# A change to a kernel

A Trainium2 kernel in raw Bass. Each change is traced through the code before it is run; then its result is given, and at the end why.

## The inputs

From the reference program:

~~~python
D_MODEL = 1024
BATCH = 1
SEQ = 256
DEPTH = 2
HEAD_DIM = 64
N_ATTN_HEADS = 8
N_KV_HEADS = 2
GQA_GROUP = N_ATTN_HEADS // N_KV_HEADS
ATTN_WIDTH = N_ATTN_HEADS * HEAD_DIM
KV_WIDTH = N_KV_HEADS * HEAD_DIM
ROPE_DIM = HEAD_DIM // 4
ROPE_THETA = 500000.0
DILATED_PATTERNS = ((128, 1), (512, 4), (2048, 16))
ATTN_BLOCK = 128
SSM_HEAD_DIM = 64
SSM_HEADS = 16
SSM_INNER = SSM_HEADS * SSM_HEAD_DIM
SSM_GROUPS = 2
D_STATE = 128
CONV_WIDTH = 4
CHUNK = 128
CONV_CH = SSM_INNER + 2 * SSM_GROUPS * D_STATE
MIX_WIDTH = ATTN_WIDTH + SSM_INNER
Q_END = ATTN_WIDTH
K_END = Q_END + KV_WIDTH
V_END = K_END + KV_WIDTH
Z_END = V_END + SSM_INNER
XBC_END = Z_END + CONV_CH
IN_PROJ = XBC_END + SSM_HEADS
FFN_HIDDEN = ((8 * D_MODEL + 3 * 256 - 1) // (3 * 256)) * 256
EPS = 1e-5
DEPTH_2 = 4
N_HEADS = D_MODEL // HEAD_DIM
D_FF = 2816
NORM_EPS = 1e-6
N_MIXERS = 3
REL_BUCKETS = 32
REL_MAX_DIST = 1024
QBLK = 128
A_KV_HEADS = 2
A_WINDOW = 128
B_KV_GROUPS = 4
CMP_LEN = 32
def setup_inputs(seed=0):
    out = dict(first_inputs(seed))
    for name, value in second_inputs(seed + 1).items():
        if name != "x":
            out[name + "_2"] = value
    return out
def setup_inputs(seed=0):
    import zlib
    import numpy as np
    out = dict(_drawn_inputs(seed))
    spreads = {}
    factors = {}
    for name, (base, spread) in spreads.items():
        noise = np.random.default_rng([zlib.crc32(name.encode()), seed]).standard_normal(out[name].shape)
        drawn = base * np.exp(spread * noise) if base else spread * noise
        out[name] = __import__('jax').numpy.asarray(drawn.astype(out[name].dtype))
    for name, factor in factors.items():
        out[name] = (out[name] * factor).astype(out[name].dtype)
    return out
~~~

## The kernel

This version passes the check below. Parts that the changes do not touch are left out, as marked.

~~~python
import math
from contextlib import ExitStack
import numpy as np
import concourse.bass as bass
from concourse import mybir
F32 = mybir.dt.float32
F32R = mybir.dt.float32r
I32 = mybir.dt.int32
ALU = mybir.AluOpType
ACT = mybir.ActivationFunctionType
AX_X = mybir.AxisListType.X
P = 128
SEQ = 256
NT = SEQ // P
D = 1024
KT = D // P
# ... lines 17 to 38 left out
NCMP = (SEQ - CMP_LEN) // CMP_STRIDE + 1
# ... lines 40 to 122 left out
def build_block(nc, T, out, stages):
    a = b = units = pairs = proj = gains = dups = outs = pre = post = 0
    for k, s in enumerate(stages):
        s.k = k
        s.a0, s.b0, s.unit0, s.pair0, s.proj0 = a, b, units, pairs, proj
        s.gain0, s.dup0, s.out0, s.pre, s.post = gains, dups, outs, pre, post
        outs += s.kind != "final"
        pre += s.kind != "final"
# ... lines 131 to 140 left out
            dups += DUPS[s.kind]
    A_TOTAL, B_TOTAL = a, b
    ctx = ExitStack()
    with ctx:
        def sb(name, shape, dt=F32):
            return ctx.enter_context(nc.sbuf_tensor(name, shape, dt))
        def sem(name):
# ... lines 148 to 154 stand in the diff
        raw_b = sb("raw_b", [P, 2, SLOT_B])
        hi_b, lo_b = sb("hi_b", [P, 2, SLOT_B], F32R), sb("lo_b", [P, 2, SLOT_B], F32R)
        h_hi, h_lo = sb("h_hi", [P, 2, SEQ], F32R), sb("h_lo", [P, 2, SEQ], F32R)
        const = sb("const", [P, KEPT_COLS])
        cols = sb("cols", [P, 4, P])
        small = sb("small", [P, SMALL])
        arena = sb("arena", [P, 18432])
# ... lines 162 to 172 left out
        def ar(at, width):
            assert at + width <= 18432
            return arena[:, at:at + width]
# ... lines 176 to 178 left out
        qT2 = ar(9216, 2048).rearrange("p (u t) -> p u t", u=8)
        kT2 = ar(11264, 2048).rearrange("p (u t) -> p u t", u=8)
        v2 = ar(13312, 2048).rearrange("p (t d) -> p t d", t=NT)
        probs = [ar(at, 768).rearrange("p (h c) -> p h c", h=2) for at in (15360, 16128, 6144)]
        probT = ar(16896, 1536).rearrange("p (b c) -> p b c", b=2)
        junk = ar(16896, 1024)
# ... lines 185 to 190 stand in the diff
        kcd = ar(16384, 128).rearrange("p (g h n) -> p g h n", g=BG, h=2)
        vcb = ar(14912, 256).rearrange("p (g d) -> p g d", g=BG)
        gates = ar(15168, 96).rearrange("p (t c) -> p t c", t=NT)
        craw = ar(15360, 1024).rearrange("p (m u t) -> p m u t", m=2, u=2)
        zsh = ar(16896, 4 * 272).rearrange("p (g t) -> p g t", g=BG)
        zpos = [ar(6144, 1024), ar(7168, 1024)]
# ... lines 197 to 204 left out
        conv = ar(8192, CT * SEQ).rearrange("p (c t) -> p c t", c=CT)
# ... lines 206 to 244 left out
        ones = sm(128)
        hid2, cmx, cden, gexp = shared[:, 0:128], shared[:, 128:160], shared[:, 160:192], shared[:, 192:288]
        rtab = sm(16)
        acc = ctx.enter_context(nc.psum_tensor("acc", [P, 4, 512], F32))
        gu = ctx.enter_context(nc.psum_tensor("gu", [P, 2, 512], F32))
        tp = ctx.enter_context(nc.psum_tensor("tp", [P, 2, 512], F32))
        accx = acc[:, :, :].rearrange("p (t h) n -> p t (h n)", t=NT)
        a_full = [sem("a_full0"), sem("a_full1")]
        b_full = [sem("b_full0"), sem("b_full1")]
        a_hi, a_lo, a_used = sem("a_hi"), sem("a_lo"), sem("a_used")
        b_hi, b_lo, b_used = sem("b_hi"), sem("b_lo"), sem("b_used")
        x_ready = [sem("x_ready0"), sem("x_ready1")]
        loaded, cols_ps, rows_ps = sem("loaded"), sem("cols_ps"), sem("rows_ps")
        angles, setup_dve, setup_act, bias_row_ready = sem("angles"), sem("setup_dve"), sem("setup_act"), sem("bias_row_ready")
        scratch_out, scratch_in = sem("scratch_out"), sem("scratch_in")
        out_done, post_sq = sem("out_done"), sem("post_sq")
# ... lines 261 to 267 stand in the diff
        score_ready, soft_ready, exp_ready, rden_ready, prob_ready = sem("score_ready"), sem("soft_ready"), sem("exp_ready"), sem("rden_ready"), sem("prob_ready")
        pt_ready, pt_whole, pt_act, pt_dve = sem("pt_ready"), sem("pt_whole"), sem("pt_act"), sem("pt_dve")
        o_ready, o_hi, o_lo = sem("o_ready"), sem("o_hi"), sem("o_lo")
        rope_pe, rope_dve = sem("rope_pe"), sem("rope_dve")
        tap3, conved, silued = sem("tap3"), sem("conved"), sem("silued")
        x_turned, xs_act, xs_dve, bc_half, bc_out = sem("x_turned"), sem("xs_act"), sem("xs_dve"), sem("bc_half"), sem("bc_out")
        dt_neg, dt_exp, dt_one, dt_log, dt_done = sem("dt_neg"), sem("dt_exp"), sem("dt_one"), sem("dt_log"), sem("dt_done")
        cs_ps, cs_out, decays, xdec_ready = sem("cs_ps"), sem("cs_out"), sem("decays"), sem("xdec_ready")
        row_ps, seg_ready, seg_exp, m_ready = sem("row_ps"), sem("seg_ready"), sem("seg_exp"), sem("m_ready")
        state_ps, state_out, ydiag_ps, yoff_ps = sem("state_ps"), sem("state_out"), sem("ydiag_ps"), sem("yoff_ps")
        skip_ready, y_ready = sem("skip_ready"), sem("y_ready")
        zsh_clear, zsh_full, w2_full = sem("zsh_clear"), sem("zsh_full"), sem("w2_full")
        z_ready, z_hi, z_lo = sem("z_ready"), sem("z_hi"), sem("z_lo")
        cmp_hid, hid_turned, hid_out, hid_rep = sem("cmp_hid"), sem("hid_turned"), sem("hid_out"), sem("hid_rep")
        cmp_kv, ckv_out = sem("cmp_kv"), sem("ckv_out")
        cmp_s, cmp_sub, cmp_exp, cmp_p = sem("cmp_s"), sem("cmp_sub"), sem("cmp_exp"), sem("cmp_p")
        cmp_pt, cmp_pt_out = sem("cmp_pt"), sem("cmp_pt_out")
        flip_ready, flip_act, final_sq = sem("flip_ready"), sem("flip_act"), sem("final_sq")
        stored = sem("stored")
# ... lines 287 to 328 left out
        def hi_slot_a(act, n, width=256, par=None):
            par = n % 2 if par is None else par
            act.wait_ge(a_full[par], fills(n, par, 32))
            if not isinstance(n, int) or n >= 2:
                act.wait_ge(a_used, n - 1)
            nc.scalar.activation(a_view(hi_a, par)[:, :, 0:width], a_view(raw_a, par)[:, :, 0:width],
                                 ACT.Copy).then_inc(a_hi, 1)
# ... lines 336 to 344 left out
        def hi_slot_b(act, m, par):
# ... lines 346 to 348 left out
            nc.scalar.activation(hi_b[:, par, :], raw_b[:, par, :], ACT.Copy).then_inc(b_hi, 1)
# ... lines 350 to 357 left out
        turn_bank = acc[:, :, :].rearrange("p (t h) (k c) -> p t h k c", t=NT, k=4)
        turn_others = [gu[:, 0, :], gu[:, 1, :], tp[:, 0, :], tp[:, 1, :]]
        def turn_y_pe(pe, L):
            for tt in range(NT):
                pe.wait_ge(yn_ready, 2 * L + tt + 1)
                for kt in range(KT):
# ... lines 364 to 367 left out
        def turn_y_act(act, L, col):
            for q in range(4):
                act.wait_ge(yturned, 4 * L + q + 1)
                for e in range(2):
                    kt = 2 * q + e
                    ins = nc.scalar.activation(oT_hi[:, 4 + kt, :], turn_others[q][:, e * 256:(e + 1) * 256],
                                               ACT.Copy, scale=col(kt))
# ... lines 375 to 403 left out
        def keep_warm(n):
            for _ in range(n):
                nc.tensor.matmul(tp[:, 0, 0:P], ident, C("flip"), start=True, stop=True)
# ... lines 407 to 415 left out
        def pre_act(act, s):
            col = pre_col(s)
            for t in range(NT):
                for h in range(2):
                    act.wait_ge(turned, 4 * s.pre + 2 * t + h + 1)
                    if t == 0 and h == 0 and s.k == 0:
                        wait_x(act, s, 0, 0)
                    for kt in range(4 * h, 4 * h + 4):
                        ins = nc.scalar.activation(xT_hi[:, kt, t * P:(t + 1) * P], turn_bank[:, t, h, kt % 4, :],
                                                   ACT.Copy, scale=col(kt))
                    ins.then_inc(turn_hi, 1)
                square_x(act, s, t)
            if s.k and stages[s.k - 1].kind in ("A", "C"):
                ahead_a(hi_slot_a, act, s.a0 + 1)
        def square_x(act, s, t):
            wait_x(act, s, t, 1)
            act.drain()
            nc.scalar.activation(junk, x[:, t, :], ACT.Square, scale=D ** -0.5, accum_out=ssx[:, t:t + 1]).then_inc(sq_act, 1)
        def by_t(v):
            return v.rearrange("p (t c) -> p t c", t=NT)
        def rows_act(act, s):
            act.wait_ge(rb_ps, s.pre + 1)
            nc.scalar.activation(rb, tp[:, 1, 0:256], ACT.Copy).then_inc(rb_ready, 1)
        def pre_dve(dve, s):
            col = pre_col(s)
            for h in range(2):
                dve.wait_ge(turn_hi, 4 * s.pre + 2 + h + 1)
                for kt in range(4 * h, 4 * h + 4):
                    ins = nc.vector.scalar_tensor_tensor(by_t(xT_lo[:, kt, :]), turn_bank[:, :, h, kt % 4, :],
                                                         col(kt), by_t(xT_hi[:, kt, :].bitcast(F32)), ALU.mult, ALU.subtract)
                ins.then_inc(turn_lo, 1)
            dve.wait_ge(rstdx_ready, 2 * s.pre + 2)
            if s.kind == "B":
                nc.vector.tensor_scalar(nrstdx, rstdx, -1.0, None, ALU.mult)
            for t in range(NT):
                ins = nc.vector.tensor_scalar(diag[:, t, :], ident, rstdx[:, t:t + 1], None, ALU.mult)
            ins.then_inc(diag_ready, 1)
            if s.kind == "ffn":
                lo_slot_b(dve, s.b0, 0)
            ahead_a(lo_slot_a, dve, s.a0 + 1)
        def rows_pe(pe, s):
            pe.wait_ge(diag_ready, s.pre + 1)
            for t in range(NT):
                mm = nc.tensor.matmul(tp[:, 1, t * P:(t + 1) * P], ones, diag[:, t, :], start=True, stop=True)
            mm.then_inc(rb_ps, 1)
        def added_norm(s):
            return not (s.kind == "hybrid" or (s.kind == "ffn" and s.block == 1))
        def wait_out(eng, s, t, c):
            if 2 * t + c < 3:
                eng.wait_ge(out_done, 3 * s.out0 + 2 * t + c + 1)
            elif s.kind == "ffn":
                eng.wait_ge(b_used, s.b0 + FT)
            else:
                eng.wait_ge(a_used, s.a0 + KINDS[s.kind][1])
        def post_act(act, s):
# ... lines 471 to 473 left out
            for t in range(NT):
                for c in range(2):
                    wait_out(act, s, t, c)
                    nc.scalar.activation(junk[:, c * 512:(c + 1) * 512], acc[:, 2 * t + c, :], ACT.Square, scale=scale,
                                         accum_out=ssy[:, 2 * t + c:2 * t + c + 1]).then_inc(post_sq, 1)
                act.drain()
        def post_dve(dve, s):
            def half(v, t, c):
                return v[:, t, c * 512:(c + 1) * 512]
            if not added_norm(s):
                for t in range(NT):
                    for c in range(2):
                        wait_out(dve, s, t, c)
                        if s.kind == "ffn":
                            ins = nc.vector.scalar_tensor_tensor(half(x, t, c), acc[:, 2 * t + c, :], rstdx[:, t:t + 1], half(x, t, c),
                                                                 ALU.mult, ALU.add)
                        else:
                            ins = nc.vector.tensor_tensor(half(x, t, c), acc[:, 2 * t + c, :], half(x, t, c), ALU.add)
# ... lines 492 to 495 left out
            for t in range(NT):
                dve.wait_ge(post_sq, e + 2 * t + 1)
                nc.vector.tensor_tensor(half(xn, t, 0), acc[:, 2 * t, :], gain_b[:, 0:512], ALU.mult)
                dve.wait_ge(post_sq, e + 2 * t + 2)
                nc.vector.tensor_tensor(half(xn, t, 1), acc[:, 2 * t + 1, :], gain_b[:, 512:1024], ALU.mult)
                dve.wait_ge(rstdy_ready, 2 * s.post + t + 1)
                dve.drain()
# ... lines 503 to 509 stand in the diff
                        rows_pe(pe, s)
                    if part != 1:
                        pe.wait_ge((turn_hi, None, turn_lo)[part], (4 * s.pre + 2 + q + 1, None, 2 * s.pre + q + 1)[part])
# ... lines 513 to 540 stand in the diff
                for c in range(2):
                    for i, (l, w) in enumerate(((lhs_hi, w_hi), (lhs_hi, w_lo), (lhs_lo, w_hi))):
                        mm = nc.tensor.matmul(acc[:, 2 * t + c, :], l[:, t * P:(t + 1) * P], w[:, c * 512:(c + 1) * 512],
                                              start=(start and i == 0), stop=(stop and i == 2))
                    if stop and 2 * t + c < 3:
                        mm.then_inc(out_done, 1)
            return mm
        def ffn_out_pe(pe, m, pm, start=False, stop=False):
            pe.wait_ge(hid_lo, m + 1)
            pe.wait_ge(b_lo, m + 1)
            down_pe(h_hi[:, pm, :], h_lo[:, pm, :], hi_b[:, pm, :], lo_b[:, pm, :], start, stop).then_inc(b_used, 1)
# ... lines 552 to 564 left out
        def ffn_last_pe(pe, s):
            def bank_pe(pm, t, c, stop):
                w = slice(c * 512, (c + 1) * 512)
                for i, (l, r) in enumerate(((h_hi, hi_b), (h_hi, lo_b), (h_lo, hi_b))):
                    mm = nc.tensor.matmul(acc[:, 2 * t + c, :], l[:, pm, t * P:(t + 1) * P], r[:, pm, w],
# ... lines 570 to 572 left out
            pe.wait_ge(hid_lo, m + 1)
            pe.wait_ge(b_lo, m + 1)
            for t, c in ((0, 0), (0, 1), (1, 0)):
                bank_pe(0, t, c, False)
            pe.wait_ge(hid_lo, m + 2)
            pe.wait_ge(b_lo, m + 2)
            for c in range(2):
                bank_pe(1, 0, c, True).then_inc(out_done, 1)
            bank_pe(0, 1, 1, False).then_inc(b_used, 1)
# ... lines 582 to 590 stand in the diff
                act.wait_ge(b_used, m - 1)
            nc.scalar.activation(h_hi[:, pm, :], hh32[:, pm, :], ACT.Copy).then_inc(hid_hi, 1)
            if more_a:
                hi_slot_a(act, n + 2, par=pa)
# ... lines 595 to 607 stand in the diff
            if more_a and more_b:
                lo_slot_a(dve, n + 2, par=pa)
            if more_b:
                lo_slot_b(dve, m + 1, 1 - pm)
        def ffn_tiles(eng, s, tile):
            def pair(i, more_a, end):
                for e in range(2):
# ... lines 615 to 625 left out
        def ffn_dve(dve, s):
            pre_dve(dve, s)
            dve.wait_ge(rb_ready, s.pre + 1)
            ffn_tiles(dve, s, ffn_tile_dve)
            post_dve(dve, s)
        def ffn_sync(sp, s):
# ... lines 632 to 639 left out
            def tile(n, m, j, pa, pm):
# ... lines 641 to 647 left out
                sp.dma_start(raw_b[:, pm, :], down[bass.ds(j * P, P), :]).then_inc(b_full[pm], 16)
# ... lines 649 to 676 left out
        def proj_pe(pe, s, i):
            n, p, mode, width = s.a0 + i, s.proj0 + i, proj_modes(s)[i], slot_words(s, i)
            bank = gu[:, p % 2, :]
            w_hi, w_lo = a_view(hi_a, n), a_view(lo_a, n)
            jobs = []
            if mode == "f":
                jobs = [("f", e * 256, e * P, P) for e in range(2)]
            elif mode == "m":
                jobs = [("f", 0, 0, P)] + [("t", 256 + t * P, P, P, t) for t in range(NT)]
            else:
                jobs = [("t", t * 256, 0, width, t) for t in range(NT)]
            pe.wait_ge(a_lo, n + 1)
# ... lines 689 to 695 stand in the diff
                for kt in range(KT):
                    wh, wl = w_hi[:, kt, c0:c0 + w], w_lo[:, kt, c0:c0 + w]
                    first, last = kt == 0, kt == KT - 1
                    if job[0] == "f":
                        o = bank[:, o0:o0 + 256]
                        nc.tensor.matmul(o, wh, xT_hi[:, kt, :], start=first, stop=False)
                        nc.tensor.matmul(o, wh, xT_lo[:, kt, :], start=False, stop=False)
                        mm = nc.tensor.matmul(o, wl, xT_hi[:, kt, :], start=False, stop=last)
                    else:
                        o, t = bank[:, o0:o0 + w], job[4]
                        xh, xl = xT_hi[:, kt, t * P:(t + 1) * P], xT_lo[:, kt, t * P:(t + 1) * P]
# ... lines 707 to 709 left out
            mm.then_inc(a_used, 1)
        def proj_done(eng, p):
            eng.wait_ge(proj_out[p % 2], p // 2 + 1)
        def evacuate(eng, s, i, copy):
            n, p = s.a0 + i, s.proj0 + i
            eng.wait_ge(a_used, n + 1)
            copy(gu[:, p % 2, :]).then_inc(proj_out[p % 2], 1)
        def scaled(out, bank, rows=slice(0, P)):
            n = out.shape[1]
            return nc.vector.tensor_tensor(out, bank.rearrange("p (u t) -> p u t", u=n),
                                           rb[rows, :].unsqueeze(1).broadcast_to([out.shape[0], n, SEQ]), ALU.mult)
        def by_token(out, bank, func=ACT.Copy, factor=None):
# ... lines 722 to 724 left out
        def out_pe(pe, s, slots):
            n_out = OUT_SLOTS[s.kind]
            first = s.a0 + KINDS[s.kind][1] - n_out
            for r in slots:
# ... lines 729 to 734 left out
                if r == n_out - 1:
                    last_out_pe(s, n, r).then_inc(a_used, 1)
# ... lines 737 to 741 left out
                mm.then_inc(a_used, 1)
        def last_out_pe(s, n, r):
            for t in range(NT):
                for c in range(2):
                    for e in range(2):
# ... lines 747 to 749 left out
                        w_hi, w_lo = hi_a[:, n % 2, w], lo_a[:, n % 2, w]
                        for i, (l, w) in enumerate(((l_hi, w_hi), (l_hi, w_lo), (l_lo, w_hi))):
                            mm = nc.tensor.matmul(acc[:, 2 * t + c, :], l, w, start=False, stop=(e == 1 and i == 2))
# ... lines 753 to 778 left out
        def scores_pe(pe, s, w):
# ... lines 780 to 784 left out
            for hh in range(2):
                r = slice(64 * hh, 64 * hh + 64)
                bank = acc[:, 2 * (g % 2) + hh, :]
# ... lines 788 to 790 left out
        def turn_probs_pe(pe, s, w):
# ... lines 792 to 795 left out
            for hh in range(2):
                for t in range(NT):
                    mm = nc.tensor.transpose(gu[:, 0, hh * 256 + t * P:hh * 256 + (t + 1) * P],
# ... lines 799 to 802 left out
            for hh in range(2):
                mm = nc.tensor.transpose(gu[:, 1, hh * P:(hh + 1) * P], probs[g % 3][:, hh, 256:384], ident)
            mm.then_inc(pt_ready, 1)
        def values_pe(pe, s, w):
# ... lines 807 to 814 left out
            for hh, c in ((0, c0), (1, c1)):
                r = slice(64 * hh, 64 * hh + 64)
                bank = tp[r, o % 2, :]
# ... lines 818 to 858 left out
        def attention_act(act, s, steps):
            W, nb = n_units(s), branches(s)
            for k in steps:
                if 0 <= k - 2 < W:
                    g = s.unit0 + k - 2
                    act.wait_ge(pt_ready, 2 * split_units(s, k - 2) - 1)
                    nc.scalar.activation(probT[:, g % 2, 0:512], gu[:, 0, :], ACT.Copy).then_inc(pt_act, 1)
# ... lines 866 to 879 left out
                if 0 <= k - 2 < W and (k - 2) % nb == nb - 1:
# ... lines 881 to 883 left out
                    nc.scalar.activation(oT_hi[:, u, :], tp[:, o % 2, 0:256], ACT.Copy).then_inc(o_hi, 1)
        def soft_dve(dve, s, k):
# ... lines 886 to 888 left out
            nc.vector.scalar_tensor_tensor(prob, acc[:, 2 * b:2 * b + 2, 0:384], HD ** -0.5, unit(s, k)[4],
                                           ALU.mult, ALU.add)
            dve.drain()
            soft_max_dve(dve, s, k)
        def soft_max_dve(dve, s, k):
            g = s.unit0 + k
            b, prob = g % 2, probs[g % 3]
            if s.kind == "A":
                nc.vector.tensor_tensor(prob[:, :, 128:256], prob[:, :, 128:256],
                                        C("window").unsqueeze(1).broadcast_to([P, 2, P]), ALU.add)
# ... lines 899 to 902 left out
            if s.kind == "A":
# ... lines 904 to 908 left out
                ins = nc.vector.tensor_tensor(sarg[:, b, :].rearrange("p (h t) -> p h t", h=2), n4, sk, ALU.add)
            ins.then_inc(soft_ready, 1)
        def rden_dve(dve, s, w):
# ... lines 912 to 914 left out
            if s.kind == "A":
                nc.vector.tensor_tensor(den[:, b, :], den[:, b, :], esink[:, b, :], ALU.add)
# ... lines 917 to 934 left out
        def attention_dve(dve, s, steps):
            W, nb = n_units(s), branches(s)
            for k in steps:
# ... lines 938 to 941 left out
                if 0 <= k - 2 < W:
                    g = s.unit0 + k - 2
                    dve.wait_ge(pt_ready, 2 * split_units(s, k - 2))
                    nc.vector.tensor_copy(probT[:, g % 2, 512:768], gu[:, 1, 0:256]).then_inc(pt_dve, 1)
                if 0 <= k - 3 < W and (k - 3) % nb == nb - 1:
# ... lines 947 to 949 left out
                    nc.vector.tensor_tensor(oT_lo[:, u, :], tp[:, o % 2, 0:256], oT_hi[:, u, :].bitcast(F32),
# ... lines 951 to 959 left out
        def half_keys(kt, c, bank):
            low, high = slice(0, 64), slice(64, 128)
            nc.vector.tensor_tensor(kt[low, c, :], bank[low, 0:256], rb[low, :], ALU.mult)
            return nc.vector.tensor_tensor(kt[high, c + 1, :], bank[high, 0:256], rb[high, :], ALU.mult)
# ... lines 964 to 990 left out
        turn_flat = tp[:, :, :].rearrange("p b c -> p (b c)")[:, 0:768]
        def score_banks(s, w):
            late = s.kind == "A" and w >= 5
            return (gu[:, 0, :], gu[:, 1, :]) if late else (acc[:, 2 * (w % 2), :], acc[:, 2 * (w % 2) + 1, :])
# ... lines 995 to 1019 left out
        def woven_turn_pe(pe, s, w):
# ... lines 1021 to 1026 left out
            for hh in range(2):
                for t in range(NT):
                    nc.tensor.transpose(tp[:, 0, hh * 256 + t * P:hh * 256 + (t + 1) * P],
                                        probs[g % 3][:, hh, t * P:(t + 1) * P], ident)
            for hh in range(2):
                mm = nc.tensor.transpose(tp[:, 1, hh * P:(hh + 1) * P], probs[g % 3][:, hh, 256:384], ident)
            mm.then_inc(pt_whole, 1)
        def woven_values_pe(pe, s, w):
# ... lines 1035 to 1038 left out
            for hh, c in ((0, c0), (1, c1)):
                bank = tp[slice(64 * hh, 64 * hh + 64), 1, :]
# ... lines 1041 to 1053 left out
        def woven_proj_pe(pe, s, i):
            n, p, mode = s.a0 + i, s.proj0 + i, proj_modes(s)[i]
            bank = gu[:, p % 2, :]
            w_hi, w_lo = a_view(hi_a, n), a_view(lo_a, n)
            pe.wait_ge(a_lo, n + 1)
            proj_done(pe, p - 2)
            for e in range(2):
                o, half = bank[:, e * 256:(e + 1) * 256], slice(e * P, (e + 1) * P)
                for kt in range(KT):
                    first, last = kt == 0, kt == KT - 1
                    if kt == KT // 2:
                        middle_pe(pe, s, 2 * i + e)
                    if mode == "f":
                        wh, wl = w_hi[:, kt, half], w_lo[:, kt, half]
                        nc.tensor.matmul(o, wh, xT_hi[:, kt, :], start=first, stop=False)
                        nc.tensor.matmul(o, wh, xT_lo[:, kt, :], start=False, stop=False)
                        mm = nc.tensor.matmul(o, wl, xT_hi[:, kt, :], start=False, stop=last)
                    else:
                        xh, xl = xT_hi[:, kt, half], xT_lo[:, kt, half]
                        nc.tensor.matmul(o, xh, w_hi[:, kt, :], start=first, stop=False)
                        nc.tensor.matmul(o, xh, w_lo[:, kt, :], start=False, stop=False)
                        mm = nc.tensor.matmul(o, xl, w_hi[:, kt, :], start=False, stop=last)
                if e == 1:
                    mm.then_inc(a_used, 1)
                end_pe(pe, s, 2 * i + e)
        def woven_out_pe(pe, s, r):
# ... lines 1080 to 1085 left out
            for e in range(2):
                k = 2 * r + e
                for t in range(NT):
                    if t:
                        middle_pe(pe, s, 2 * i + e)
                    for c in range(2):
                        w = slice(e * D + c * 512, e * D + (c + 1) * 512)
                        l_hi, l_lo = oT_hi[:, k, t * P:(t + 1) * P], oT_lo[:, k, t * P:(t + 1) * P]
                        w_hi, w_lo = hi_a[:, n % 2, w], lo_a[:, n % 2, w]
                        nc.tensor.matmul(acc[:, 2 * t + c, :], l_hi, w_hi, start=(k == 0), stop=False)
                        nc.tensor.matmul(acc[:, 2 * t + c, :], l_hi, w_lo, start=False, stop=False)
                        mm = nc.tensor.matmul(acc[:, 2 * t + c, :], l_lo, w_hi, start=False, stop=False)
                if e == 1:
                    mm.then_inc(a_used, 1)
# ... lines 1100 to 1135 left out
        def turned_act(act, s, w):
            g = s.unit0 + w
            act.wait_ge(pt_whole, woven_units(s, w))
            nc.scalar.activation(probT[:, g % 2, :], turn_flat, ACT.Copy).then_inc(pt_act, 1)
        def values_act(act, s, w):
            act.wait_ge(o_ready, s.pair0 + w + 1)
            nc.scalar.activation(oT_hi[:, w, :], tp[:, 1, 256:512], ACT.Copy).then_inc(o_hi, 1)
# ... lines 1143 to 1154 left out
        def ahead_act(act, s, i):
            act.wait_ge(a_used, s.a0 + i + 1)
            ahead_a(hi_slot_a, act, s.a0 + i + 2)
        def ac_dve(dve, s):
# ... lines 1159 to 1161 left out
            dve.wait_ge(rb_ready, s.pre + 1)
# ... lines 1163 to 1178 left out
        def values_dve(dve, s, w):
            dve.wait_ge(o_hi, s.pair0 + w + 1)
            nc.vector.tensor_tensor(oT_lo[:, w, :], tp[:, 1, 256:512], oT_hi[:, w, :].bitcast(F32),
                                    ALU.subtract).then_inc(o_lo, 1)
        def woven_soft_dve(dve, s, w):
# ... lines 1184 to 1186 left out
            scores = gu[:, :, 0:384] if late else acc[:, 2 * (w % 2):2 * (w % 2) + 2, 0:384]
            dve.wait_ge(score_ready, g + 1)
            nc.vector.scalar_tensor_tensor(prob, scores, HD ** -0.5, unit(s, w)[4], ALU.mult, ALU.add)
# ... lines 1190 to 1212 left out
        def b_pe(pe, s):
# ... lines 1214 to 1217 left out
            for m in range(2):
                pe.wait_ge(z_lo, m + 1)
                for q in range(2):
                    n = s.a0 + 11 + 2 * m + q
                    pe.wait_ge(a_lo, n + 1)
                    for kk in range(8):
# ... lines 1224 to 1227 left out
                        for l, w in ((xh, wh), (xh, wl), (xl, wh)):
                            mm = nc.tensor.matmul(tp[0:64, m, 0:256], l, w, start=(j == 0 and l is xh and w is wh),
                                                  stop=(j == CJ - 1 and l is xl))
                    mm.then_inc(a_used, 1)
            for m in range(2):
                pe.wait_ge(cmp_hid, m + 1)
                for e in range(2):
                    mm = nc.tensor.transpose(acc[:, m, 64 * e:64 * e + 64], hidt[0:64, m, e * P:(e + 1) * P], ident[0:64, 0:64])
# ... lines 1236 to 1238 left out
            for e in range(2):
                mm = nc.tensor.matmul(gu[:, 0, 0:64], w2dup[:, 0, e, :], hid2[:, 64 * e:64 * e + 64],
# ... lines 1241 to 1244 left out
            for g in range(BG):
                for e in range(2):
                    mm = nc.tensor.matmul(gu[:, 1, g * HD:(g + 1) * HD], hr[:, e, g, :], w2dup[:, 1, e, 0:HD],
# ... lines 1248 to 1250 left out
            for t in range(NT):
                for u in range(8):
                    c = 256 * t + 32 * u
                    mm = nc.tensor.matmul(gu[:, 0, c:c + 32], qT2[:, u, t * P:(t + 1) * P], kcd[:, u // 2, :, :],
# ... lines 1255 to 1259 left out
            for g in range(BG):
                for t in range(NT):
                    mm = nc.tensor.transpose(tp[:, g // 2, 256 * (g % 2) + t * P:256 * (g % 2) + (t + 1) * P],
# ... lines 1263 to 1268 left out
        def b_act(act, s):
            pre_act(act, s)
            rows_act(act, s)
            for i in range(11):
# ... lines 1273 to 1280 left out
                if i in (3, 5):
                    m = (i - 3) // 2
                    act.wait_ge(z_ready, m + 1)
                    nc.scalar.activation(oT_hi[:, 4 * m:4 * m + 4, :], zpos[m].rearrange("p (k t) -> p k t", k=4), ACT.Copy)\
# ... lines 1285 to 1290 left out
            for m in range(2):
                for q in range(2):
                    ahead_a(hi_slot_a, act, s.a0 + 11 + 2 * m + q + 2)
                act.wait_ge(a_used, s.a0 + 13 + 2 * m)
                nc.scalar.activation(hidt[0:64, m, :], tp[0:64, m, 0:256], ACT.Gelu_apprx_tanh).then_inc(cmp_hid, 1)
            act.wait_ge(hid_turned, 1)
            nc.scalar.activation(hid2, acc[:, 0, 0:P], ACT.Copy).then_inc(hid_out, 1)
            act.wait_ge(cmp_kv, 1)
            for h in range(2):
                r = slice(64 * h, 64 * h + 64)
                ins = nc.scalar.activation(kcd[r, :, h, :], gu[r, 0, 0:64].rearrange("p (g n) -> p g n", g=BG), ACT.Copy)
            ins.then_inc(ckv_out, 1)
            act.wait_ge(cmp_kv, 2)
            nc.scalar.activation(vcb, gu[:, 1, 0:256].rearrange("p (g n) -> p g n", g=BG), ACT.Copy).then_inc(ckv_out, 1)
# ... lines 1305 to 1307 left out
            for q in range(2):
                act.wait_ge(cmp_pt, q + 1)
                nc.scalar.activation(pcT[:, 2 * q:2 * q + 2, :], tp[:, q, :].rearrange("p (g t) -> p g t", g=2),
                                     ACT.Copy).then_inc(cmp_pt_out, 1)
# ... lines 1312 to 1314 left out
        def b_dve(dve, s):
            pre_dve(dve, s)
            nc.vector.memset(kcd, 0.0)
            dve.wait_ge(rb_ready, s.pre + 1)
            nc.vector.memset(zsh, 0.0).then_inc(zsh_clear, 1)
            for i in range(11):
# ... lines 1321 to 1323 left out
                if i in (2, 4):
# ... lines 1325 to 1327 left out
                    for g in range(BG):
                        src = zsh[:, g, :].rearrange("p (n c) -> p c n", c=CMP_STRIDE)
                        for half in range(2):
                            pos = cols[:, 1, 48 + 16 * m + 8 * half:48 + 16 * m + 8 * half + 8].unsqueeze(2).broadcast_to([P, 8, 16])
                            ins = nc.vector.tensor_tensor(z4[:, 8 * half:8 * half + 8, g, :], src[:, 0:16:2, half:half + 16],
                                                          pos, ALU.add)
# ... lines 1334 to 1345 left out
            nc.vector.tensor_scalar(gexp, gexp, 1.0, None, ALU.add)
# ... lines 1347 to 1350 left out
            for e in range(2):
                for g in range(BG):
                    c = 64 * e + 16 * g
                    ins = nc.vector.tensor_copy(hr[:, e, g, :, 0:16], acc[:, 1, c:c + 16].unsqueeze(1).broadcast_to([P, 4, 16]))
# ... lines 1355 to 1359 left out
            for t in range(NT):
                nc.vector.scalar_tensor_tensor(p4[:, t, :, 0:16], gu[:, 0, 256 * t:256 * t + 256].rearrange("p (h c) -> p h c", h=NH),
                                               HD ** -0.5, C("cmpbias")[:, 16 * t:16 * t + 16].unsqueeze(1).broadcast_to([P, NH, 16]),
                                               ALU.mult, ALU.add)
# ... lines 1364 to 1376 left out
            for t in range(NT):
                nc.vector.tensor_reduce(dn[:, t, :].unsqueeze(2), p4[:, t, :, 0:16], AX_X, ALU.add)
# ... lines 1379 to 1392 left out
        def hybrid_pe(pe, s):
            L = s.layer
            pre_pe(pe, s)
            for i in range(14):
# ... lines 1397 to 1400 left out
                for r, after in HY_ROPES.values():
                    if i == after:
# ... lines 1403 to 1406 left out
                        nc.tensor.matmul(tp[:, r % 2, 0:(512 if r else 256)], C("rot"), src,
# ... lines 1408 to 1415 left out
        def ssd_early_pe(pe, s):
            L = s.layer
            pe.wait_ge(silued, 6 * L + 6)
            for g in range(SSM_GROUPS):
                nc.tensor.transpose(tp[:, 0, g * P:(g + 1) * P], conv[:, 8 + g, 0:P], ident)
            for c in range(NT):
                for g in range(SSM_GROUPS):
                    nc.tensor.matmul(tp[:, 1, (2 * c + g) * P:(2 * c + g + 1) * P], conv[:, 8 + g, c * P:(c + 1) * P],
# ... lines 1424 to 1427 left out
            nc.tensor.matmul(tp[:, 0, 288:304], ones, da[:, 0:16], start=True, stop=True).then_inc(cs_ps, 1)
# ... lines 1429 to 1467 left out
        def hybrid_act(act, s):
# ... lines 1469 to 1502 left out
            nc.scalar.activation(btok, tp[:, 0, 0:256].rearrange("p (g n) -> p g n", g=2), ACT.Copy).then_inc(bc_half, 1)
            nc.scalar.activation(cbT, tp[:, 1, :].rearrange("p (c g l) -> p c g l", c=2, g=2), ACT.Copy).then_inc(bc_out, 1)
# ... lines 1505 to 1509 left out
            nc.scalar.activation(xs[:, 0, :], gu[:, :, :].rearrange("p g n -> p (g n)"), ACT.Copy).then_inc(xs_act, 1)
            for c in range(NT):
# ... lines 1512 to 1515 left out
                if c == 0:
                    act.wait_ge(state_ps, L + 1)
                    nc.scalar.activation(st0, gu[:, :, :].rearrange("p g n -> p (g n)"), ACT.Copy).then_inc(state_out, 1)
# ... lines 1519 to 1528 left out
        def hybrid_dve(dve, s):
# ... lines 1530 to 1569 left out
            def softplus():
# ... lines 1571 to 1577 left out
                nc.vector.tensor_scalar(dt_w, dt_u, 1.0, None, ALU.add).then_inc(dt_one, 1)
# ... lines 1579 to 1596 left out
            dve.wait_ge(rb_ready, s.pre + 1)
# ... lines 1598 to 1625 left out
            for c in range(NT):
# ... lines 1627 to 1634 left out
                if c == 0:
                    nc.vector.tensor_copy(xs[:, 1, :], tp[:, :, :].rearrange("p g n -> p (g n)")).then_inc(xs_dve, 1)
# ... lines 1637 to 1642 left out
            for c in range(NT):
                dve.wait_ge(skip_ready, 2 * L + c + 1)
                dve.wait_ge(ydiag_ps, 2 * L + c + 1)
                banks = tp if c == 0 else acc[:, 0:2, :]
# ... lines 1647 to 1669 left out
        def pre_pool(pool, s):
            for t in range(NT):
                pool.wait_ge(sq_act, 2 * s.pre + t + 1)
# ... lines 1673 to 1707 left out
        def final_act(act, s):
# ... lines 1709 to 1712 left out
            for b in range(4, 8):
                act.wait_ge(flip_ready, b + 1)
                flip_out(lambda o, i: nc.scalar.activation(o, i, ACT.Copy), b).then_inc(flip_act, 1)
# ... lines 1716 to 1745 left out
        def setup_pe(pe):
# ... lines 1747 to 1750 left out
            nc.tensor.matmul(tp[0:NH, 1, 0:384], rtab[0:NBUCKET, :], C("bucket", NBUCKET), start=True, stop=True).then_inc(rows_ps, 1)
        def setup_dve_(dve):
# ... lines 1753 to 1779 left out
            nc.vector.tensor_tensor(bias_row[0:NH, :], tp[0:NH, 1, 0:384], C("future", NH), ALU.add).then_inc(bias_row_ready, 1)
# ... lines 1781 to 1853 left out
~~~

## The check

Each version is built for the chip and then run in the instruction-level simulator with its race detector on. The run must end, and the outputs must be finite and agree with the reference within bounds. A version can fail by a data race, a semaphore race, a deadlock, NaN or inf, wrong values, a read of memory that it has not written, or a refusal by the build. The simulator fills memory that was never written with NaN and refuses most reads of bytes that still belong to an earlier tile.

## Change 1, to the kernel above

~~~diff
--- before.py
+++ after.py
@@ -148,7 +148,8 @@
             return ctx.enter_context(nc.semaphore(name))
         x = sb("x", [P, NT, D])
         rb = sb("rb", [P, SEQ])[:, :]
-        xT_hi, xT_lo = sb("xT_hi", [P, KT, SEQ], F32R), sb("xT_lo", [P, KT, SEQ], F32R)
+        xT = sb("xT", [P, 2, KT, SEQ], F32R)
+        xT_hi, xT_lo = xT[:, 0, :, :], xT[:, 1, :, :]
         oT_hi, oT_lo = sb("oT_hi", [P, 12, SEQ], F32R), sb("oT_lo", [P, 12, SEQ], F32R)
         raw_a = sb("raw_a", [P, 2, SLOT])
         hi_a, lo_a = sb("hi_a", [P, 2, SLOT], F32R), sb("lo_a", [P, 2, SLOT], F32R)
@@ -185,6 +186,8 @@
         diag = ar(17920, 256).rearrange("p (t c) -> p t c", t=NT)
         gs = ar(16384, 512).rearrange("p (b t) -> p b t", b=2)
         sg = ar(15360, 512).rearrange("p (b t) -> p b t", b=2)
+        parts = ar(13312, 1024).rearrange("p (b e t) -> p b e t", b=2, e=2)
+        gate_sum = ar(14336, 256)
         hh32 = ar(15872, 512).rearrange("p (b t) -> p b t", b=2)
         v2b = ar(13312, 1024).rearrange("p (t d) -> p t d", t=NT)
         w2dup = ar(14336, 512).rearrange("p (m e d) -> p m e d", m=2, e=2)
@@ -261,7 +264,7 @@
         sq_act, diag_ready, rb_ps, rb_ready, rstd_ready, rstdx_ready, rstdy_ready, rstdf_ready = sem("sq_act"), sem("diag_ready"), sem("rb_ps"), sem("rb_ready"), sem("rstd_ready"), sem("rstdx_ready"), sem("rstdy_ready"), sem("rstdf_ready")
         ssm_sq, yn_ready, yturned, yturn_hi, yturn_lo = sem("ssm_sq"), sem("yn_ready"), sem("yturned"), sem("yturn_hi"), sem("yturn_lo")
         turned, turn_hi, turn_lo = sem("turned"), sem("turn_hi"), sem("turn_lo")
-        hid_scaled, hid_gate, hid_ready, hid_hi, hid_lo = sem("hid_scaled"), sem("hid_gate"), sem("hid_ready"), sem("hid_hi"), sem("hid_lo")
+        hid_part, hid_scaled, hid_gate, hid_ready, hid_hi, hid_lo = sem("hid_part"), sem("hid_scaled"), sem("hid_gate"), sem("hid_ready"), sem("hid_hi"), sem("hid_lo")
         gain_full = sem("gain_full")
         proj_out = [sem("proj_out0"), sem("proj_out1")]
         k_dup = sem("k_dup")
@@ -503,7 +506,7 @@
                 for c in range(2):
                     nc.vector.scalar_tensor_tensor(half(x, t, c), half(xn, t, c), rstdy[:, t:t + 1], half(x, t, c),
                                                    ALU.mult, ALU.add).then_inc(x_ready[t], 1)
-        def first_products(pe, s, bank, w_hi, w_lo):
+        def first_products(pe, s, target, w_hi, w_lo):
             for part in range(3):
                 for q in range(2):
                     if part == 2 and q == 1:
@@ -513,28 +516,29 @@
                     for kt in range(4 * q, 4 * q + 4):
                         for e in range(2):
                             w = (w_lo if part == 1 else w_hi)[:, kt, e * P:(e + 1) * P]
-                            mm = nc.tensor.matmul(bank[:, e * 256:(e + 1) * 256], w, (xT_lo if part == 2 else xT_hi)[:, kt, :],
-                                                  start=(part == 0 and e == 0 and kt == 0), stop=(part == 2 and e == 1 and kt == KT - 1))
+                            o, opens, closes = target(e, part)
+                            mm = nc.tensor.matmul(o, w, (xT_lo if part == 2 else xT_hi)[:, kt, :],
+                                                  start=(opens and part == 0 and kt == 0), stop=(closes and part == 2 and kt == KT - 1))
             return mm
         def ffn_in_pe(pe, s, n, m, pa, pm, first=False):
             pe.wait_ge(a_hi, n + 1)
             if not isinstance(m, int) or m >= 2:
                 pe.wait_ge(hid_ready, m - 1)
             w_hi, w_lo = a_view(hi_a, pa), a_view(lo_a, pa)
+            banks = (gu, tp)[pm]
             if first:
                 pe.wait_ge(a_lo, n + 1)
-                first_products(pe, s, gu[:, pm, :], w_hi, w_lo).then_inc(a_used, 1)
+                first_products(pe, s, lambda e, part: (banks[:, e, (part // 2) * 256:(part // 2 + 1) * 256], True, True), w_hi, w_lo)\
+                    .then_inc(a_used, 1)
                 return
             for e in range(2):
-                o = gu[:, pm, e * 256:(e + 1) * 256]
                 for kt in range(KT):
-                    w = w_hi[:, kt, e * P:(e + 1) * P]
-                    nc.tensor.matmul(o, w, xT_hi[:, kt, :], start=(kt == 0), stop=False)
-                    nc.tensor.matmul(o, w, xT_lo[:, kt, :], start=False, stop=False)
+                    nc.tensor.matmul(banks[:, e, :], w_hi[:, kt, e * P:(e + 1) * P], xT[:, :, kt, :], start=(kt == 0), stop=False)
                 if e == 0:
                     pe.wait_ge(a_lo, n + 1)
                 for kt in range(KT):
-                    mm = nc.tensor.matmul(o, w_lo[:, kt, e * P:(e + 1) * P], xT_hi[:, kt, :], start=False, stop=(kt == KT - 1))
+                    mm = nc.tensor.matmul(banks[:, e, 0:256], w_lo[:, kt, e * P:(e + 1) * P], xT_hi[:, kt, :], start=False,
+                                          stop=(kt == KT - 1))
             mm.then_inc(a_used, 1)
         def down_pe(lhs_hi, lhs_lo, w_hi, w_lo, start, stop):
             for t in range(NT):
@@ -582,9 +586,11 @@
             bank_pe(1, 1, 0, True).then_inc(out_done, 1)
             bank_pe(1, 1, 1, True).then_inc(b_used, 1)
         def ffn_tile_act(act, n, m, pa, pm, more_a, more_b):
-            act.wait_ge(hid_scaled, m + 1)
+            act.wait_ge(a_used, n + 1)
             if not isinstance(m, int) or m >= 2:
                 act.wait_ge(hid_ready, m - 1)
+            nc.scalar.activation(parts[:, pm, :, :], (gu, tp)[pm][:, :, 256:512], ACT.Copy).then_inc(hid_part, 1)
+            act.wait_ge(hid_scaled, m + 1)
             nc.scalar.activation(sg[:, pm, :], gs[:, pm, :], ACT.Silu).then_inc(hid_gate, 1)
             act.wait_ge(hid_ready, m + 1)
             if not isinstance(m, int) or m >= 2:
@@ -595,13 +601,18 @@
             if more_b:
                 hi_slot_b(act, m + 1, 1 - pm)
         def ffn_tile_dve(dve, n, m, pa, pm, more_a, more_b):
-            dve.wait_ge(a_used, n + 1)
-            nc.vector.tensor_tensor(gs[:, pm, :], gu[:, pm, 0:256], rb, ALU.mult).then_inc(hid_scaled, 1)
+            banks = (gu, tp)[pm]
+            dve.wait_ge(hid_part, m + 1)
+            nc.vector.tensor_tensor(gate_sum, banks[:, 0, 0:256], parts[:, pm, 0, :], ALU.add)
+            dve.drain()
+            nc.vector.tensor_tensor(gs[:, pm, :], gate_sum, rb, ALU.mult).then_inc(hid_scaled, 1)
+            nc.vector.tensor_tensor(parts[:, pm, 1, :], banks[:, 1, 0:256], parts[:, pm, 1, :], ALU.add)
+            dve.drain()
             dve.wait_ge(hid_gate, m + 1)
             if not isinstance(m, int) or m >= 2:
                 dve.wait_ge(hid_lo, m - 1)
                 dve.wait_ge(hid_hi, m - 1)
-            nc.vector.tensor_tensor(hh32[:, pm, :], sg[:, pm, :], gu[:, pm, 256:512], ALU.mult).then_inc(hid_ready, 1)
+            nc.vector.tensor_tensor(hh32[:, pm, :], sg[:, pm, :], parts[:, pm, 1, :], ALU.mult).then_inc(hid_ready, 1)
             dve.wait_ge(hid_hi, m + 1)
             nc.vector.tensor_tensor(h_lo[:, pm, :], hh32[:, pm, :], h_hi[:, pm, :].bitcast(F32), ALU.subtract)\
                 .then_inc(hid_lo, 1)
@@ -689,7 +700,7 @@
             if p >= 2:
                 proj_done(pe, p - 2)
             if i == 0:
-                first_products(pe, s, bank, w_hi, w_lo).then_inc(a_used, 1)
+                first_products(pe, s, lambda e, part: (bank[:, e * 256:(e + 1) * 256], e == 0, e == 1), w_hi, w_lo).then_inc(a_used, 1)
                 return
             for job in jobs:
                 o0, c0, w = job[1:4]
~~~

### Trace

1. The hunks, in order.
 - `xT` becomes one [P, 2, KT, SEQ] F32R tensor; `xT_hi` and `xT_lo` become views of it.
 - Arena views: `parts` at 13312–14336, `gate_sum` at 14336–14592.
 - Semaphore `hid_part` is added.
 - `first_products` takes `target(e, part)`, giving the output, an open flag and a close flag.
 - `ffn_in_pe` uses `(gu, tp)[pm]`: two banks per tile, with 512-column matmuls over `xT[:, :, kt, :]`.
 - `ffn_tile_act` waits on `a_used`, copies columns 256:512 of both banks to `parts`, then increments `hid_part`.
 - `ffn_tile_dve` adds the halves, with drains.
 - `proj_pe` passes a lambda for its old bank.

2. `xT`: is the operand legal? It is F32R, with steps of 2048 and 1 elements, giving 2×256 = 512 columns into one 2 KiB bank. The Trainium skill's PSUM page allows 512 fp32 per matmul. A multi-dimensional moving operand against a flat output also appears in `kcd[:, u // 2, :, :]` into `gu[:, 0, c:c + 32]`. Slices and bitcasts of the views keep their shapes. SBUF size does not change.

3. First tile, pm = 0: `target` gives `gu[:, e, 0:256]` for parts 0 and 1, and `gu[:, e, 256:512]` for part 2. Is a start missing on columns 256:512? At part 0, kt 0, `opens` is True for each e, so banks 0 and 1 each get one start. By the PSUM page that clears the written bits of the whole bank. Part 2's first matmul finds clear bits and overwrites; kt 1 to 7 add. Low columns hold w_hi·x_hi + w_lo·x_hi and high columns w_hi·x_lo, so the three products are present once each. The missing stop on low columns does not matter on hardware, since stop has no effect there.

4. Later tiles: e = 0, kt = 0 starts all 512 columns with w_hi against x_hi and x_lo. kt 1 to 7 accumulate; the w_lo products then add into 0:256 only. e = 1 opens the other bank. The sum is the same.

5. `proj_pe`: opens is `e == 0`, closes is `e == 1`. Start falls on part 0, e 0, kt 0 and stop on part 2, e 1, kt 7, exactly as the removed expression did.

6. Tile parity: FFN_HIDDEN = ((8192 + 767) // 768)·256 = 11·256 = 2816, so FT = 22, an even number. Each ffn stage begins on pm = 0 if b0 advances by 22. `pm` also indexes the Python list in `b_full[pm]`, so indexing the tuple `(gu, tp)` is sound.

7. Who orders a bank's reuse? PE for m waits `hid_ready` ≥ m−1, the completion of tile m−2's final multiply. On m = 2 that is 1, from tile 0. ACT's copy precedes `hid_part`, on which DVE waits before its two bank reads, and those precede `hid_ready`. Tile 21 uses `tp`, and tile 20 `gu`, under the same chain.

8. Do ACT and DVE meet in a bank? ACT waits `a_used` ≥ n+1, so PE has finished the tile. DVE waits `hid_part` ≥ m+1, so the copy has completed. ACT next reads `tp` only after `hid_ready` ≥ m+1, which follows DVE's reads of `gu`. PE meanwhile works in the other pair or in `acc`.

9. `parts[pm]`: ACT overwrites for m after `hid_ready` ≥ m−1, which follows DVE's last read of that slot. The in-place add has identical input and output patterns, then a drain, before the final multiply. `gate_sum` is written, drained, and read by DVE alone. The gate sum reaches `gs` before `hid_scaled`. Each add has one PSUM input and one SBUF input, which VectorE permits.

10. Deadlock? Tile 0: PE finishes, `a_used` rises, ACT posts `hid_part` = 1, DVE posts `hid_scaled` = 1, ACT posts `hid_gate` = 1, DVE posts `hid_ready` = 1. PE's tile 1 needs no `hid_ready`; tile 2 needs 1. ACT's added wait needs `a_hi` and `a_lo` for n+1. On steady trips `more_a` prepares slot n+2 during tile m, so slots are prepared before they are needed. No cycle appears.

11. `tp` is newly used by the ffn. Who else touches it there? `rows_pe`, inside the first tile, writes `tp[:, 1, 0:256]`, and `rows_act` reads it after `rb_ps`. Tile 1's e = 1 then starts bank `tp[:, 1]`. PE waits `a_hi` ≥ a0+2 and, before any e = 1 matmul, `a_lo` ≥ a0+2. There is no direct `rb_ready` wait. The e = 0 half writes `tp[:, 0]`, which `rows_act` does not read.

12. Does `a_lo` imply that `rows_act` is done? In `pre_dve`, `lo_slot_b(dve, s.b0, 0)` precedes `ahead_a(lo_slot_a, dve, s.a0 + 1)`. The low slot subtracts the high slot, which ACT makes in `hi_slot_b` and signals by `b_hi`. If ACT issues that copy after `rows_act`, then `b_hi`, `lo_slot_b` and `a_lo` put the read before PE's e = 1 write, ACT being strict FIFO. If ACT issues it before, nothing printed orders the pair and the detector would name a race. The body of `ffn_act`, and that of `lo_slot_b`, are left out, so this stays open.

13. `keep_warm` writes `tp[:, 0, 0:P]`. Its calls are not printed. A call before tile 1 or after `ffn_last_pe`'s waits on `hid_lo` would be harmless; one inside the loop is not shown.

14. Arena overlap: 13312–14592 also holds `v2`, `v2b` and the start of `w2dup`. `v2` and `v2b` belong to mixer stages that finish before the ffn's `x` is ready. `w2dup` is loaded by DMA, and any wait guarding that load is left out. The live ffn buffers `sg`, `hh32`, `gs`, `junk` and `diag` start at 15360 or above, past 14592.

15. Entry and exit: the first tile now takes `gu` bank 1 too. It follows `turn_hi`, which follows the finished previous stage through `x_ready`, so old reads of `gu` and `tp` are over. The following stage's `rows_pe` likewise comes after all tiles.

16. Weighing: arithmetic, written bits, bank reuse and handshakes close on printed lines. The riskiest access is tile 1's write of `tp[:, 1]` against `rows_act`; the line that may close it is `pe.wait_ge(a_lo, n + 1)` before e = 1, behind `lo_slot_b`. If that chain does not hold, a data race comes first. No printed line makes a failure certain, so the forecast leans narrowly to a pass.

Verdict before the run: it passes the check (chance of passing: 55 in 100).

### Result

The version failed with a data race.

~~~text
PsumBankConflict: PSUM bank conflict (core 0): PE WRITE(tp) and the earlier Activation READ(tp) both use PSUM bank 7, partitions 0-31, and nothing orders them: the earlier instruction is Activation instruction #146 and engine PE is only synchronized with Activation instructions through #145.
Prior Instruction I-1762 : ACT Activation wait:S[rb_ps]>=2 out=[dt.float32@rb_set:[[256, 128], [1, 256]]] in=[dt.float32@tp_set+512:[[1024, 128], [1, 256]], 0, 1, 0] func=ActivationFunctionType.Copy  update:S[rb_ready]++1
Current Instruction I-8635 :  PE Matmult out=[dt.float32@tp_set+512:[[1024, 128], [1, 512]]] in=[dt.float32r@xT_set:[[4096, 128], [2048, 2], [1, 256]], dt.float32r@hi_a_set+2176:[[4096, 128], [1, 128]]] start_tensor_calc=True stop_tensor_calc=False tile_size=(128, 128) tile_position=(0, 0) 
~~~

## Trying a fix

Step 12 left this open. I-1762 is the `rows_act` read, Activation #146; I-8635 is the 512-column write to `tp[:, 1]`, synchronized only through #145. `a_lo` therefore misses the read. PE must wait for `rb_ready` before e = 1; e = 0 uses another bank.

~~~diff
--- before.py
+++ after.py
@@ -537,4 +537,5 @@
                 if e == 0:
                     pe.wait_ge(a_lo, n + 1)
+                    pe.wait_ge(rb_ready, s.pre + 1)
                 for kt in range(KT):
                     mm = nc.tensor.matmul(banks[:, e, 0:256], w_lo[:, kt, e * P:(e + 1) * P], xT_hi[:, kt, :], start=False,
~~~

`rb_ready` reaches `s.pre + 1` when the copy of `tp[:, 1]` completes, so the conflicting write follows it. The copy needs only `rb_ps`, issued in the first tile, so no cycle is likely; later tiles find the count reached. The remaining risk is a second race: `gate_sum` shares bytes with `w2dup`, whose load is left out, and the arena views of the left-out lines are unknown. The outlook is favourable. Chance of passing: 77 in 100.

The patched version failed with a data race.

~~~text
RaceCondition: Single-core race (core 0)
WRITE(arena) without proper synchronization with prior op READ(arena) which is DVE instruction #1347, but this WRITE is only synchronized with DVE instructions through #1345. The current op is SDMA packets on HWDGE queue of SP (qSPDynamicHW) engines 0,1,2,3,4,5,6,7,8,9,10,11,12,13,14,15 (#451 on engine 0).
Prior Instruction I-5882 : DVE TensorTensor out=[dt.float32@arena_set+16640:[[18432, 128], [1, 256]]] in=[dt.float32@arena_set+14336:[[18432, 128], [1, 256]], dt.float32@rb_set:[[256, 128], [1, 256]]] op=AluOpType.mult  update:S[hid_scaled]++1
Current Instruction I-550 :  SP DMACopy out=[dt.float32@arena_set+14336:[[18432, 128], [128, 2], [1, 64]]] in=[dt.float32@in_b_cmp_w2_2_set:[[64, 128], [8192, 2], [1, 64]]] queue=qSPDynamicHW mode=Copy oob_is_err=True cce_op=AluOpType.bypass single_packet=False ant_dge_precooked=True  update:S[w2_full]+=16
~~~

### A second try, on top of the first

The first fault is gone: the `rb_ready` wait closed it, and another race shows. I-5882 is DVE #1347, the multiply that reads `gate_sum` at arena column 14336. I-550 is the SP load of `w2dup`, whose view starts at the same column; it is synchronized with DVE only through #1345. The load's lines are left out; it likely relies on bytes that were idle before the change. Placing `gate_sum` at 14336 set this off; step 14 had named the overlap. The sum needs space that the load does not touch. `gs[:, pm, :]` serves: it is written at the same point, ACT's earlier read of it precedes `hid_gate`, on which DVE waited, and the drain separates the add from the in-place multiply. `parts` ends at 14336, outside `w2dup`.

~~~diff
--- before.py
+++ after.py
@@ -188,5 +188,4 @@
         sg = ar(15360, 512).rearrange("p (b t) -> p b t", b=2)
         parts = ar(13312, 1024).rearrange("p (b e t) -> p b e t", b=2, e=2)
-        gate_sum = ar(14336, 256)
         hh32 = ar(15872, 512).rearrange("p (b t) -> p b t", b=2)
         v2b = ar(13312, 1024).rearrange("p (t d) -> p t d", t=NT)
@@ -605,7 +604,7 @@
             banks = (gu, tp)[pm]
             dve.wait_ge(hid_part, m + 1)
-            nc.vector.tensor_tensor(gate_sum, banks[:, 0, 0:256], parts[:, pm, 0, :], ALU.add)
-            dve.drain()
-            nc.vector.tensor_tensor(gs[:, pm, :], gate_sum, rb, ALU.mult).then_inc(hid_scaled, 1)
+            nc.vector.tensor_tensor(gs[:, pm, :], banks[:, 0, 0:256], parts[:, pm, 0, :], ALU.add)
+            dve.drain()
+            nc.vector.tensor_tensor(gs[:, pm, :], gs[:, pm, :], rb, ALU.mult).then_inc(hid_scaled, 1)
             nc.vector.tensor_tensor(parts[:, pm, 1, :], banks[:, 1, 0:256], parts[:, pm, 1, :], ALU.add)
             dve.drain()
~~~

With `gate_sum` gone, no ffn buffer named on a printed line lies in `w2dup`'s columns 14336 to 14848. The sum sits in `gs`, whose slot ACT has finished reading, and the in-place multiply uses identical patterns after a drain. No wait or count changes. The remaining risk is another early load into the columns of `parts`, from a view on a left-out line; the failing message shows none, so a pass is likely. Chance of passing: 84 in 100.

The patched version passed the check.

The runs confirm both repairs: the first patch removed the bank race, and the second, run only together with it, removed the arena race. The patched version was not run on a chip. It cures both faults and keeps the change; it gives up only the separate `gate_sum` buffer. The wait is repeated for later tiles, where the count is already reached. That the load relies on previously idle bytes remains a guess at left-out lines.

## Why change 1 failed

The deciding rule is that two engines may not access one bank and quadrant unordered; it stands in the message and on the skill's PSUM page. That page says hardware neither arbitrates nor stalls, so a late Activation would collide or read overwritten values. The matmuls between the broadcast and this write give the copy time, so on hardware an overlap is possible but not certain (not run). Before the change `ffn_in_pe` put the products of each tile in `gu` alone, so no weight gate had to cover the broadcast.

The second fault has the same form in SBUF: a DMA write must be ordered after the last engine read of its bytes. Before the change no ffn buffer on a printed line lay under `w2dup`, so an early load met no printed read by the tiles.

The trace in hindsight. Steps 11 and 12 reached the exact pair, with "no direct `rb_ready` wait", and step 12 left it open. Step 16 then went wrong: it called `pe.wait_ge(a_lo, n + 1)` the line that "may close it" and forecast a pass, so the close rested on an unseen ACT order.

The printed code pointed the other way. `ahead_a(lo_slot_a, dve, s.a0 + 1)` ends `pre_dve`, and `ffn_dve` waits for `rb_ready` only after `pre_dve`, so DVE itself gives `a_lo` no tie to the broadcast. Only a later `hi_slot_b` or `hi_slot_a` on ACT could have supplied one, and no printed line did.

Step 14 also named the second fault's overlap and that any guard of the `w2dup` load was unseen, but step 16 did not weigh it.

The numbers of steps 2, 3 and 6 hold: 512 columns per bank, one start per bank in a tile, FT = 22. Step 13's `keep_warm` question is not a reported pair.

To carry over. When a change moves matmul outputs into a PSUM bank that another helper still uses, name the wait that follows another engine's last access, read or write, to the same quadrants of that bank. A semaphore that only signals prepared weights does not count unless its chain passes that access. Ask the same of a new scratch view laid over bytes that a DMA fills for a later stage.
